# A change to a kernel

A Trainium2 kernel in raw Bass. Each change is traced through the code before it is run; then its result is given, and at the end why.

## The inputs

From the reference program:

~~~python
D_MODEL = 1024
BATCH = 1
SEQ = 1024
DEPTH = 1
DEC_BATCH = 8
DEC_SEQ = 4
PAST_LEN = 2048
PAGE_SIZE = 128
A_HEADS = 8
A_HD = 64
A_W = A_HEADS * A_HD
A_LORA_W = 64
A_LORA_A = 64
A_LORA_G = 128
LNX_EPS = 64e-5
L2_EPS = 1e-24
B_GROUPS = 4
B_GW = 128
B_W = B_GROUPS * B_GW
POOL_WINDOWS = (2, 4, 8, 16)
POOL_BUF = 15
C_HEADS = 8
C_HD = 64
C_W = C_HEADS * C_HD
C_KV = 2
C_HPG = C_HEADS // C_KV
C_KVW = C_KV * C_HD
CMP_BLOCK = 64
N_SEL = 16
WINDOW = 512
Q_BLOCK = 128
FORCE_SCORE = 1e4
NEG = -1e30
N_BUCKETS = 32
MAX_DIST = 128
N_MEM = 256
M_HEADS = 4
M_HD = 128
M_W = M_HEADS * M_HD
D_FF = 4 * D_MODEL
RMS_EPS = 1e-6
OFF_R = 0
OFF_WL = OFF_R + A_W
OFF_K = OFF_WL + A_LORA_W
OFF_V = OFF_K + A_W
OFF_AL = OFF_V + A_W
OFF_GL = OFF_AL + A_LORA_A
A_COLS = OFF_GL + A_LORA_G
OFF_POOL = A_COLS
OFF_Q = OFF_POOL + B_W
OFF_KV = OFF_Q + C_W
OFF_CG = OFF_KV + 6 * C_KVW
OFF_MG = OFF_CG + 3 * C_HEADS
N_IN = OFF_MG + 3 * D_MODEL
~~~

The reference program's inputs, by name, type and shape:

~~~text
x_prompt: float32 [1, 1024, 1024]
x_sample: float32 [8, 4, 1024]
state_rwkv: float32 [1, 8, 8, 64, 64]
state_shift: float32 [1, 8, 1792]
state_pool: float32 [1, 8, 15, 512]
cache_cmp_k: float32 [1, 160, 128, 2, 64]
cache_cmp_v: float32 [1, 160, 128, 2, 64]
cache_slc_k: float32 [1, 160, 128, 2, 64]
cache_slc_v: float32 [1, 160, 128, 2, 64]
cache_win_k: float32 [1, 8, 512, 2, 64]
cache_win_v: float32 [1, 8, 512, 2, 64]
cache_mem_k: float32 [1, 8, 256, 4, 128]
cache_mem_v: float32 [1, 8, 256, 4, 128]
page_table: int32 [8, 16]
mem_prompt: float32 [1, 256, 1024]
rel_bias: float32 [32, 8]
norm_mix_g: float32 [1, 1024]
w_in: float32 [1, 1024, 6680]
shift_mu: float32 [1, 1792]
rwkv_w0: float32 [1, 512]
rwkv_w2: float32 [1, 64, 512]
rwkv_a0: float32 [1, 512]
rwkv_a2: float32 [1, 64, 512]
rwkv_g2: float32 [1, 128, 512]
rwkv_kk: float32 [1, 512]
rwkv_ka: float32 [1, 512]
rwkv_rk: float32 [1, 8, 64]
rwkv_lnx_g: float32 [1, 512]
rwkv_lnx_b: float32 [1, 512]
pool_w: float32 [1, 4, 128, 128]
pool_scale: float32 [1, 512]
nsa_q_g: float32 [1, 64]
nsa_k_g: float32 [1, 3, 64]
w_br_a: float32 [1, 512, 1024]
w_br_b: float32 [1, 512, 1024]
w_br_c: float32 [1, 512, 1024]
w_out: float32 [1, 1024, 1024]
norm_memx_g: float32 [1, 1024]
norm_mem_g: float32 [1, 1024]
w_mq: float32 [1, 1024, 512]
w_mk: float32 [1, 1024, 512]
w_mv: float32 [1, 1024, 512]
mem_q_g: float32 [1, 128]
mem_k_g: float32 [1, 128]
w_mo: float32 [1, 512, 1024]
norm_ffn_g: float32 [1, 1024]
w_ff1: float32 [1, 1024, 4096]
w_ff2: float32 [1, 4096, 1024]
~~~

## The kernel

This version passes the check below. Parts that the changes do not touch are left out, as marked.

~~~python
from contextlib import ExitStack
import numpy as np
import concourse.bass as bass
from concourse import mybir
class Shared:
    pass
F32 = mybir.dt.float32
I32 = mybir.dt.int32
F32R = mybir.dt.float32r
ALU = mybir.AluOpType
ACT = mybir.ActivationFunctionType
AX = mybir.AxisListType
P = 128
D = 1024
KD = D // P
TP = 1024
DB, DT = 8, 4
TS = DB * DT
T = TP + TS
# ... lines 20 to 23 left out
NTI = TP // P
# ... lines 25 to 43 left out
B_R, B_K, B_V, B_WA, B_G, B_POOL, B_Q = 0, 4, 8, 12, 13, 14, 18
NSHIFT = 14
# ... lines 46 to 54 left out
def shape_constants():
    cols, sheets = {}, []
    def put(name, a):
        b = np.zeros((P, a.shape[1]), np.float32)
        b[:a.shape[0]] = a
        cols[name] = (sum(s.shape[1] for s in sheets), a.shape[1])
        sheets.append(b)
# ... lines 62 to 66 left out
    def chunk_masks(tag, n, levels, size):
        i, t = np.arange(n)[:, None], np.arange(n)[None, :]
        same = i // size == t // size
        put("strict" + tag, (same & (i < t)) * 1.0)
        put("incl" + tag, (same & (i <= t)) * 1.0)
        c = np.arange(32)[None, :]
        r = i % 32
        put("eye" + tag, (r == c) * 1.0)
        for l in range(levels):
# ... lines 76 to 83 stand in the diff
    put("edge", np.where(r[:, None] < r[None, :], 0.0, NEG))
    put("edgeT", np.where(r[None, :] < r[:, None], 0.0, NEG))
    put("own16", (r[:, None] // 16 == np.arange(8)[None, :]) * 1.0)
    put("rep16", (np.arange(16)[:, None] == r[None, :] % 16) * 1.0)
    m = np.zeros((P, 2))
    m[64, 0] = m[65, 1] = 1
    put("shiftrow", m)
    put("poolcnt", np.concatenate([np.repeat((1.0 / np.minimum(w, np.arange(16) + 1))[None], P, 0)
# ... lines 92 to 104 left out
    put("edgeS", np.where(np.arange(4)[None, :] <= t[:, None], NEG, 0.0))
    put("grp", (r[:, None] % 32 // 16 == np.arange(2)[None, :]) * 1.0)
    put("mhead", (r[:, None] % 32 // 4 == np.arange(4)[None, :]) * 1.0)
    put("heads4", ((r[:, None] // 16 == r[None, :] // 16) & (t[:, None] == t[None, :])) * 1.0)
    m = np.arange(-14, 16)
    put("cmask", (r[:, None] - 64 * m[None, :] - 63 >= 0) * 1.0)
    resident = sum(x.shape[1] for x in sheets)
# ... lines 112 to 118 stand in the diff
    ratio = np.log(np.maximum(n, 1) / 16) / np.log(8)
    bucket = np.where(n < 16, n, np.minimum(16 + (ratio * 16).astype(np.int64), 31))
    onehot = (bucket[None, :] == np.arange(32)[:, None]) & (dist >= 0)[None]
    onehot = np.concatenate([onehot, (dist < 0)[None]], 0)
    return cols, resident, np.concatenate(sheets, 1).astype(np.float32), keep.astype(np.float32), onehot.astype(np.float32)
CCOL, RESIDENT, SHEET, KEEP, ONEHOT = shape_constants()
def stage_load(nc, K):
    ctx = ExitStack()
    with ctx:
# ... lines 128 to 130 left out
        block = ctx.enter_context(nc.Block())
# ... lines 132 to 136 left out
        def _(e):
            e.dma_start(K.cst[:, :], K.d["sheet"][:, 0:RESIDENT]).then_inc(s_const, 16)
            e.dma_start(K.keep[:, :], K.d["keep"].partition_broadcast(P)).then_inc(s_const, 16)
# ... lines 140 to 176 left out
        def _(e):
            e.wait_ge(s_const, 48)
            ident = K.c("ident")
            e.wait_ge(s_prow, 16 * K.n_prow)
            e.transpose(K.ps[:, 4, 0:NPAR], prow[:, :], ident[0:NPAR, 0:NPAR]).then_inc(s_par, 1)
# ... lines 182 to 214 left out
def side_moves(block, K, name, moves):
    s_moved = K.sem(name + "_moved")
    @block.gpsimd
    def _(e):
        for dst, src in moves:
            e.dma_start(dst, src).then_inc(s_moved, 16)
        e.wait_ge(s_moved, 16 * len(moves))
def stage_rms(nc, K, name, src, hi, lo, gain, ntok, moves=()):
    nchunk = -(-ntok // NW)
    w = ntok // nchunk
    ctx = ExitStack()
# ... lines 226 to 228 left out
        block = ctx.enter_context(nc.Block())
# ... lines 230 to 276 left out
        def _(e):
            for m in range(nblk):
                e.activation(hi[:, m, :], src[:, m, :], ACT.Copy).then_inc(s_hi, 1)
        @block.vector
        def _(e):
            for m in range(nblk):
                e.wait_ge(s_hi, m + 1)
                e.tensor_tensor(lo[:, m, :], src[:, m, :], hi[:, m, :].bitcast(F32), ALU.subtract)
NRAW = 3
NSPL = 2
def weight_slots(nc, K, ctx, tag, kb, nraw=NRAW):
# ... lines 288 to 292 left out
    W.s_in = K.sems(tag + "_weights_in", nraw)
# ... lines 294 to 299 left out
    for src in pieces:
# ... lines 301 to 321 left out
def stage_proj_a(nc, K, xs, first, count, xh, xl, moves=()):
    ctx = ExitStack()
# ... lines 324 to 330 left out
        block = ctx.enter_context(nc.Block())
# ... lines 332 to 338 left out
        def _(e):
            for m in range(count):
                load_block(e, W, m, [K.d["w_in"][0, :, c0:c0 + w] for c0, w in BLOCKS[first + m]])
        @block.tensor
        def _(e):
            for m in range(count):
                e.wait_ge(W.s_lo, m + 1)
                if m >= 2:
                    e.wait_ge(s_raw, m - 1)
                product(e, K, W, m, xh, xl, 3 * (m % 2), range(KD)).then_inc(W.s_mm, 1)
# ... lines 349 to 398 left out
def stage_rwkv_prep(nc, K, xs, ld):
    KK, A, L = K.oA, K.oB, K.oC
    ctx = ExitStack()
    with ctx:
# ... lines 403 to 405 left out
        block = ctx.enter_context(nc.Block())
        s_w, s_th = K.sem("rw_lora_in"), K.sem("rw_tanh")
        s_z, s_sig = K.sem("rw_lora_product"), K.sem("rw_sigmoid")
# ... lines 409 to 411 left out
        def _(e):
            e.dma_start(w2[0:64, :], K.d["rwkv_w2"][0]).then_inc(s_w, 16)
            e.dma_start(w2[64:128, :], K.d["rwkv_a2"][0]).then_inc(s_w, 16)
        @block.scalar
        def _(e):
            e.activation(xs[0:64, B_WA, :], xs[0:64, B_WA, :], ACT.Tanh).then_inc(s_th, 1)
            for m in range(8):
                e.wait_ge(s_z, m + 1)
                dst = (ld if m < 4 else A)[:, m % 4, :].rearrange("p (c n) -> p c n", c=NC3)
# ... lines 421 to 475 left out
def stage_rwkv_scan(nc, K, xs, ld, tag, n, levels, nchunk, tbase, S0, mid):
    KK, B, L = K.oA, K.oB, K.oC
    sample = tag == "S"
    ctx = ExitStack()
    with ctx:
        C = 32
        FINE, COARSE = levels
        nb = n // C
        sb = lambda nm, sh: ctx.enter_context(nc.sbuf_tensor("sc" + tag + nm, sh, F32))
        D1, D2 = sb("D1", [P, 4, n]), sb("D2", [P, 4, n])
        EN = sb("EN", [P, 4, n])
        NB = min(2, nchunk)
        KtR2 = sb("KtR", [P, NB, 4, 2, n])
        Bt2, Kc2 = sb("Bt", [P, NB, 4, n]), sb("Kc", [P, NB, 4, n])
        fac = sb("fac", [P, NB, 4])
        BtT, KcT, VT = sb("BtT", [n, 512]), sb("KcT", [n, 512]), sb("VT", [n, 512])
        MT, RBT, NT, RKT = (sb(x, [n, 8, n]) for x in ("MT", "RBT", "NT", "RKT"))
        X, XT = (sb(x, [n, 8, C]) for x in ("X", "XT"))
        MD, Mn = sb("MD", [n, 8, C]), sb("Mn", [n, FINE, 8, C])
        T1 = sb("T1", [n, 8, 2 * C])
# ... lines 496 to 500 left out
        RH, SA = xs[0:n, B_WA, 0:512], xs[0:n, B_WA, 512:1024]
# ... lines 502 to 505 left out
        block = ctx.enter_context(nc.Block())
        sem = lambda nm: K.sem(f"sc{tag}_{nm}")
        s_d, s_e = sem("exponents"), sem("decays")
        s_prep = sem("operands")
        s_tr, s_trc = sem("turned"), sem("turned_copied")
        s_ab, s_msk = sem("scores"), sem("scores_masked")
        s_mn, s_t1, s_t1c, s_z, s_x = sem("level_masked"), sem("level_half"), sem("level_half_copied"), sem("level_step"), sem("inverse_updated")
        s_rh, s_rhc, s_sa, s_sac = sem("rhs"), sem("rhs_copied"), sem("corrections"), sem("corrections_copied")
        s_y, s_yc, s_st, s_stu = sem("outputs"), sem("outputs_copied"), sem("state_sum"), sem("state_updated")
        s_dg, s_md, s_zero = sem("blocks_unpacked"), sem("blocks_packed"), sem("inverse_zeroed")
        NST = FINE + COARSE
        ps = K.ps
        bank = lambda h: 2 * (h % 2) + h // 4
# ... lines 519 to 529 left out
        def _(e):
            def exponents(i):
                if sample:
                    e.tensor_copy(D1[:, :, :], L[:, :, tok(i)])
                else:
                    e.tensor_tensor(D1[:, :, :], L[:, :, tok(i)], mid_of(i), ALU.subtract)
                e.drain()
                e.tensor_tensor(D2[:, :, :], D1[:, :, :], ld[:, :, tok(i)], ALU.subtract).then_inc(s_d, 1)
# ... lines 538 to 556 left out
            for i in range(nchunk):
                KtR = KtR2[:, i % NB, :, :, :]
# ... lines 559 to 612 left out
                if sample:
                    e.drain()
                    bm = K.c("batch")[0:n, :].unsqueeze(2).to_broadcast([n, DB, 64])
                    for h in range(8):
# ... lines 617 to 621 left out
                        pp = 64 * (h % 2)
# ... lines 623 to 693 left out
        def _(e):
# ... lines 695 to 698 left out
            for i in range(nchunk):
# ... lines 700 to 702 left out
                for l in range(FINE):
                    e.tensor_tensor(Mn[:, l, :, :], MD[:, :, :], msk(f"lvl{l + 1}").to_broadcast([n, 8, C]),
                                    ALU.mult).then_inc(s_mn, 1)
        @block.tensor
        def _(e):
            ident = K.c("ident")
            for i in range(nchunk):
                e.wait_ge(s_prep, (2 if sample else 1) * (i + 1))
                KtR, Bt, Kc = KtR2[:, i % NB, :, :, :], Bt2[:, i % NB, :, :], Kc2[:, i % NB, :, :]
# ... lines 712 to 715 left out
                if i >= 1:
                    e.wait_ge(s_yc, i)
                for src, b0 in ((Bt, 0), (Kc, 4)):
                    if b0:
                        e.wait_ge(s_trc, 3 * i + 3)
                        if i >= 1:
                            e.wait_ge(s_stu, i)
                    for h in range(8):
                        pp = 64 * (h % 2)
                        e.matmul(ps[0:n, b0 + bank(h), 256 * pos(h):256 * pos(h) + 2 * n], src[pp:pp + 64, h // 2, :],
                                 KtR[pp:pp + 64, h // 2, :, :].rearrange("p z n -> p (z n)"), start=True, stop=True).then_inc(s_ab, 1)
                e.wait_ge(s_msk, 16 * i + 8)
                for h in range(8):
                    pp = 64 * (h % 2)
# ... lines 730 to 734 left out
                for l in range(NST):
                    if l < FINE:
                        e.wait_ge(s_mn, FINE * i + l + 1)
                    elif l == FINE + 1:
                        e.wait_ge(s_dg, i + 1)
                    for z in range(2):
# ... lines 741 to 753 left out
                        mm.then_inc(s_t1, 1)
                    for z in range(2):
# ... lines 756 to 773 left out
                        mm.then_inc(s_z, 1)
                e.wait_ge(s_x, 2 * (NST + 1) * (i + 1))
                e.wait_ge(s_msk, 16 * i + 16)
                for h in range(8):
                    pp, hh = 64 * (h % 2), h // 2
# ... lines 779 to 785 left out
                mm.then_inc(s_rh, 1)
                e.wait_ge(s_rhc, i + 1)
# ... lines 788 to 790 left out
                mm.then_inc(s_sa, 1)
                e.wait_ge(s_sac, i + 1)
                for h in range(8):
                    pp, hh = 64 * (h % 2), h // 2
# ... lines 795 to 802 left out
                mm.then_inc(s_y, 1)
                if sample:
                    for h in range(8):
                        pp = 64 * (h % 2)
                        e.wait_ge(s_sac, h + 2)
                        o = ps[pp:pp + 64, 4 + h % 2, :]
                        e.matmul(o, BtT[:, 64 * h:64 * h + 64], SAB[:, 0, :, :].rearrange("p b d -> p (b d)"), start=True, stop=False)
                        e.matmul(o, KcT[:, 64 * h:64 * h + 64], SAB[:, 1, :, :].rearrange("p b d -> p (b d)"), start=False, stop=True).then_inc(s_st, 1)
                else:
                    for h in range(8):
                        pp, hh = 64 * (h % 2), h // 2
                        o = ps[pp:pp + 64, 4, 64 * hh:64 * hh + 64]
# ... lines 815 to 820 stand in the diff
    nm = f"st{tag}{'i' if src is not None else 'o'}"
    with ctx:
        rows = ctx.enter_context(nc.sbuf_tensor(nm + "rows", [64, nb, 8, 64], F32))
        low = ctx.enter_context(nc.sbuf_tensor(nm + "low", [64, nb, 8, 64], F32)) if outs is not None else None
        block = ctx.enter_context(nc.Block())
        s_in, s_t, s_c = K.sem(nm + "_in"), K.sem(nm + "_turned"), K.sem(nm + "_copied")
        s_low, s_out = K.sem(nm + "_lowered"), K.out_sem(nm + "_stored")
        st4 = S0 if tag == "S" else S0[:, :, :].unsqueeze(2)
        if src is not None:
            @block.sync
            def _(e):
                e.dma_start(rows[:, :, :, :], src.rearrange("b h i j -> i b h j")).then_inc(s_in, 16)
            @block.tensor
            def _(e):
                e.wait_ge(s_in, 16)
# ... lines 836 to 842 left out
            def _(e):
                for b in range(nb):
                    e.wait_ge(s_t, b + 1)
                    for z in range(2):
                        e.tensor_copy(st4[64 * z:64 * z + 64, :, b, :],
                                      K.ps[0:64, b % 2, :].rearrange("p (c z d) -> p c z d", z=2, d=64)[:, :, z, :])
                    e.drain().then_inc(s_c, 1)
        else:
# ... lines 851 to 869 left out
            def _(e):
                e.wait_ge(s_c, nb)
                e.dma_start(outs.rearrange("b h i j -> i b h j"), rows[:, :, :, :]).then_inc(s_out, 16)
                e.wait_ge(s_out, 16)
def stage_rwkv_out(nc, K, xs):
    Y = K.oA
    ctx = ExitStack()
    with ctx:
# ... lines 878 to 882 left out
        block = ctx.enter_context(nc.Block())
# ... lines 884 to 887 left out
        bank = lambda z: K.ps[:, 3 * z:3 * z + 3, 0:NW]
        @block.sync
        def _(e):
            e.dma_start(g2[:, :], K.d["rwkv_g2"][0]).then_inc(s_w, 16)
            e.dma_start(spread[:, :], head_map(K, "H")).then_inc(s_w, 16)
        @block.scalar
        def _(e):
            e.activation(xs[:, B_G, :], xs[:, B_G, :], ACT.Sigmoid).then_inc(s_sg, 1)
# ... lines 896 to 972 left out
        def _(e):
            for dst, src in moves:
                e.dma_start(dst, src).then_inc(s_moved, 16)
            e.wait_ge(s_moved, 16 * len(moves))
def stage_tail_rows(nc, K, rows):
    ctx = ExitStack()
    with ctx:
        block = ctx.enter_context(nc.Block())
        s_t, s_c, s_out = K.sem("tail_turned"), K.sem("tail_copied"), K.out_sem("tail_stored")
        @block.tensor
        def _(e):
            for b in range(B_Q):
                mm = e.transpose(K.ps[0:TAIL, b // 4, P * (b % 4):P * (b % 4) + P], K.utail[:, b, :], K.c("ident"))
            mm.then_inc(s_t, 1)
        @block.vector
        def _(e):
            e.wait_ge(s_t, 1)
            e.tensor_copy(rows[:, :, :].rearrange("p b n -> p (b n)"),
                          K.ps[0:TAIL, 0:5, :].rearrange("p a n -> p (a n)")[:, 0:B_Q * P]).then_inc(s_c, 1)
        pieces = [(b, at, c0, w) for b in range(NSHIFT) for at, (c0, w) in zip((0, 64), BLOCKS[b])]
        K.tail_stores = 2 * len(pieces) + 2 + DB
        @block.sync
        def _(e):
            e.dma_start(K.d["s_state_pool"][0, :, 0:15 - DT, :], K.d["state_pool"][0, :, DT:15, :]).then_inc(s_out, 16)
            e.wait_ge(s_c, 1)
            for b, at, c0, w in pieces:
                e.dma_start(K.d["p_state_shift"][0, :, c0:c0 + w], rows[14:15, b, at:at + w]).then_inc(s_out, 16)
# ... lines 1000 to 1008 left out
def stage_pool(nc, K, up):
    ctx = ExitStack()
    with ctx:
        sb = lambda nm, sh: ctx.enter_context(nc.sbuf_tensor("po_" + nm, sh, F32))
        srow = sb("state", [DB * 15, 512])
# ... lines 1014 to 1017 left out
        block = ctx.enter_context(nc.Block())
        s_in, s_t, s_cp, s_c2 = K.sem("po_in"), K.sem("po_turned"), K.sem("po_extended"), K.sem("po_state_copied")
        s_d, s_z, s_w = K.sem("po_differences"), K.sem("po_mapped"), K.sem("po_scaled")
        @block.sync
        def _(e):
            e.dma_start(srow[:, :], K.d["state_pool"][0].rearrange("b t n -> (b t) n")).then_inc(s_in, 16)
            e.dma_start(pw[:, :, :], K.d["pool_w"][0].rearrange("g c n -> c g n")).then_inc(s_in, 16)
# ... lines 1025 to 1076 left out
    ctx = ExitStack()
# ... lines 1078 to 1081 left out
        block = ctx.enter_context(nc.Block())
        s_map = K.sem(name + "_map_in")
        @block.sync
        def _(e):
            e.dma_start(spread[:, :], head_map(K, heads)).then_inc(s_map, 16)
# ... lines 1087 to 1090 left out
        def _(e):
            for c in range(4):
                if c >= 2:
                    e.wait_ge(s_sum, c - 1)
                e.activation(sq[:, c % 2, :], q[:, c, :], ACT.Square).then_inc(s_sq, 1)
            e.wait_ge(s_me, 1)
            e.activation(rt[:, :], rt[:, :], ACT.Sqrt).then_inc(s_rt, 1)
# ... lines 1098 to 1127 left out
    ctx = ExitStack()
# ... lines 1129 to 1132 left out
        block = ctx.enter_context(nc.Block())
        s_in, s_hi, s_lo, s_mm, s_cp = K.sems("kv_w_in", 2), K.sem("kv_high"), K.sem("kv_low"), K.sem("kv_product"), K.sem("kv_copied")
# ... lines 1135 to 1137 left out
        def _(e):
            for q in range(8):
                z, k = q // 4, 2 * (q % 4)
                if q >= 2:
                    e.wait_ge(s_lo, q - 1)
                e.dma_start(raw[:, q % 2, :, :], K.d["w_in"][0, P * k:P * k + 2 * P, OFF_KV + HW * z:OFF_KV + HW * z + HW]
                            .rearrange("(k p) n -> p k n", p=P)).then_inc(s_in[q % 2], 16)
# ... lines 1145 to 1175 left out
        def _(e):
            for q in range(8):
                e.wait_ge(s_hi, q + 1)
                k = 2 * (q % 4)
                e.tensor_tensor(wl[:, k:k + 2, :], raw[:, q % 2, :, :], wh[:, k:k + 2, :].bitcast(F32), ALU.subtract).then_inc(s_lo, 1)
def stage_kv_norm(nc, K, kvt):
    ctx = ExitStack()
# ... lines 1183 to 1186 left out
        block = ctx.enter_context(nc.Block())
        s_g = K.sem("kv_gain_in")
        names = ("cmp_k", "cmp_v", "slc_k", "slc_v", "win_k", "win_v")
        K.kv_stores = 6 + 4 + 2 + 2 * DB
        s_v, s_r, s_k, s_out = K.sem("kv_mean"), K.sem("kv_rooted"), K.sem("kv_normed"), K.out_sem("kv_stored")
# ... lines 1192 to 1240 left out
    ctx = ExitStack()
# ... lines 1242 to 1245 left out
        block = ctx.enter_context(nc.Block())
        s_in, s_ms, s_mm, s_c, s_d, s_t, s_fl = (K.sem("bi_" + x) for x in (
            "in", "neg_set", "spread", "copied", "stored", "tiles_in", "tiles_flipped"))
# ... lines 1249 to 1262 left out
        def _(e):
            e.wait_ge(s_d, 16)
            v = K.bvec.tensor
            for h in range(8):
                e.dma_start(cb[:, h, :], bass.AP(tensor=v, offset=h * BVL + REV + 63 - 64 * 14 - P + 1, ap=[[1, P], [64, 30]]),
                            allow_slow_non_contiguous=True).then_inc(s_t, 16)
# ... lines 1269 to 1290 left out
    ctx = ExitStack()
# ... lines 1292 to 1295 left out
        block = ctx.enter_context(nc.Block())
# ... lines 1297 to 1325 left out
        def _(e):
            e.memset(va[:, :, :, :, 64:65], 1.0)
            for z in range(2):
                e.tensor_copy(va[:, z, :, :, 0:64], kvt[:, 0:NTI, 384 + 256 * z:512 + 256 * z].rearrange("p i (g d) -> p i g d", g=2))
# ... lines 1330 to 1376 left out
def stage_nsa_prompt(nc, K, qT, kvt, kcd, va, vbd, kh, kl, near, nearT, cb):
# ... lines 1378 to 1420 left out
    ctx = ExitStack()
    with ctx:
        sb = lambda nm, sh, d=F32: ctx.enter_context(nc.sbuf_tensor("np_" + nm, sh, d))
# ... lines 1424 to 1428 left out
        mx, nm = sb("maxes", [P, 2, 4, 2, 3]), sb("negmax", [P, 2, 4, 2])
        co = sb("coef", [P, 2, 4])
        sc, cT = sb("cmp_scores", [P, 8, 16]), sb("cmpT", [P, 2, P])
        cm, cs = sb("cmp_max", [P, 8]), sb("cmp_sum", [P, 8])
        block = ctx.enter_context(nc.Block())
# ... lines 1434 to 1439 left out
        def _(e):
            ident = K.c("ident")
            done = {"turn": 0, "shift": 0}
            def look(u, c):
                i, g = units[u]
                form, a, pieces = looks(u)[c]
                C = cbase[u] + c
# ... lines 1447 to 1543 left out
        def _(e):
# ... lines 1545 to 1550 left out
            def see(u, c):
                i, g = units[u]
                form, a, pieces = looks(u)[c]
                C = cbase[u] + c
# ... lines 1555 to 1735 left out
        def _(e):
            e.wait_ge(K.out_sem("kv_stored"), 16 * K.kv_stores)
            e.wait_ge(K.out_sem("tail_stored"), 16 * K.tail_stores)
# ... lines 1739 to 1745 left out
        def _(e):
            v = K.bvec.tensor
            for t in range(DT):
                r = slice(t, P, DT)
                e.dma_start(bias[r, 0:SS], bass.AP(tensor=v, offset=REV - PAST - t, ap=[[0, 4], [BVL, 8], [1, SS]])).then_inc(s_b, 16)
                e.dma_start(bias[r, SS:SS + SWN], bass.AP(tensor=v, offset=REV - 512 - t, ap=[[0, 4], [BVL, 8], [1, SWN]])).then_inc(s_b, 16)
# ... lines 1752 to 1779 left out
        s_in = K.sem("pi_pages_in")
        @block.sync
        def _(e):
            for b in range(DB):
                e.dma_start(pages[:, b:b + 1], bass.AP(tensor=K.d["page_table"].tensor, offset=NPG * b, ap=[[1, NPG], [0, 8], [1, 1]]),
                            allow_slow_non_contiguous=True).then_inc(s_in, 16)
        @block.vector
        def _(e):
            e.wait_ge(s_in, 16 * DB)
            e.tensor_scalar(idx[:, :], pages[:, :], 8.0, K.c("eighth"), ALU.mult, ALU.add)
def gather(e, dst, cache, idx, b):
    rows = cache[0].rearrange("g (e s) h d -> (g e) (s h d)", s=SLOTS)
    return e.indirect_dma_start(dst, None, rows, bass.IndirectOffsetOnAxis(ap=idx[:, b:b + 1], axis=0))
def stage_sample_scores(nc, K, Qbd, bias, S, vcb, ksn, kwn, idx, KT):
    ctx = ExitStack()
    with ctx:
        sb = lambda nm, sh: ctx.enter_context(nc.sbuf_tensor("ss_" + nm, sh, F32))
# ... lines 1797 to 1799 left out
        block = ctx.enter_context(nc.Block())
        s_c, s_k, s_wk = (K.sems("ss_" + x, 2) for x in ("means_in", "keys_in", "window_in"))
        s_t, s_tc = K.sem("ss_turned"), K.sem("ss_turned_copied")
# ... lines 1803 to 1819 left out
        def _(e):
            for b in range(DB):
                if b >= 2:
                    e.wait_ge(s_t, NTG * (b - 1))
                e.dma_start(wk[:, b % 2, :, :], K.d["cache_win_k"][0, b].rearrange("(i p) g d -> p i (g d)", p=P)).then_inc(s_wk[b % 2], 16)
# ... lines 1825 to 1924 left out
    ctx = ExitStack()
    with ctx:
        sb = lambda nm, sh: ctx.enter_context(nc.sbuf_tensor("sx_" + nm, sh, F32))
        nm, sm, rc = sb("negmax", [P, 2, 3]), sb("sums", [P, 2, 3]), sb("rec", [P, 2, 3])
        pc, sc, s1, s2 = sb("pc", [P, SCM]), sb("score", [P, 33]), sb("left", [P, 33]), sb("left2", [P, 33])
        m1, m2 = sb("top", [P, 8]), sb("top2", [P, 8])
        block = ctx.enter_context(nc.Block())
# ... lines 1932 to 1972 left out
        def _(e):
            for q in range(2):
                for n, z in enumerate((2, 1, 0)):
                    lo, hi = RNG[z]
                    e.wait_ge(s_mx, 3 * q + n + 1)
                    e.activation(S[:, q, lo:hi], S[:, q, lo:hi], ACT.Exp, bias=nm[:, q, z:z + 1], accum_out=sm[:, q, z:z + 1])
                    e.drain().then_inc(s_ex, 1)
        @block.tensor
        def _(e):
            for q in range(2):
                e.wait_ge(s_pc, q + 1)
                e.matmul(K.ps[:, q, 0:SCM], K.c("heads4"), pc[:, :], start=True, stop=True).then_inc(s_sc, 1)
def stage_sample_values(nc, K, S, coef, vcb, vnew, idx):
    ctx = ExitStack()
    NB4 = 20
    with ctx:
        sb = lambda nm, sh: ctx.enter_context(nc.sbuf_tensor("sv_" + nm, sh, F32))
# ... lines 1990 to 1994 left out
        block = ctx.enter_context(nc.Block())
        s_pgs, s_wv = K.sems("sv_pages_in", 3), K.sems("sv_window_in", 2)
        s_t, s_tc, s_used, s_o, s_oc, s_ot, s_fin = (K.sem("sv_" + x) for x in (
            "turned", "turned_copied", "values_used", "values", "combined", "out_turned", "out_copied"))
        @block.gpsimd
        def _(e):
            for b in range(DB):
                if b >= 3:
                    e.wait_ge(s_used, b - 2)
                gather(e, sv[:, b % 3, :], K.d["cache_slc_v"], idx, b).then_inc(s_pgs[b % 3], 16)
        @block.sync
        def _(e):
            for b in range(DB):
                if b >= 2:
                    e.wait_ge(s_used, b - 1)
                e.dma_start(wv[:, b % 2, :, :], K.d["cache_win_v"][0, b].rearrange("(i p) g d -> p i (g d)", p=P)).then_inc(s_wv[b % 2], 16)
# ... lines 2011 to 2082 left out
    ctx = ExitStack()
# ... lines 2084 to 2087 left out
        block = ctx.enter_context(nc.Block())
        s_bin = K.sems("me_branch_in", 2)
        s_b, s_sg, s_h = K.sem("me_branch_product"), K.sem("me_gate_sigmoid"), K.sem("me_weighted")
# ... lines 2091 to 2144 left out
    ctx = ExitStack()
    with ctx:
        W = weight_slots(nc, K, ctx, tag, kb)
        block = ctx.enter_context(nc.Block())
        s_out = K.sem(tag + "_taken")
        c3 = lambda ap: ap.rearrange("p (c n) -> p c n", c=NC3)
        bank = lambda m: K.ps[:, 3 * (m % 2):3 * (m % 2) + 3, 0:NW]
        @block.sync
        def _(e):
            for m in range(nblk):
                load_block(e, W, m, [w(m)])
        @block.tensor
        def _(e):
            for m in range(nblk):
                e.wait_ge(W.s_lo, m + 1)
                if m >= 2:
                    e.wait_ge(s_out, m - 1)
                product(e, K, W, m, rh, rl, 3 * (m % 2), range(kb)).then_inc(W.s_mm, 1)
        @block.scalar
        def _(e):
            for m in range(nblk):
                high_block(e, W, m, m // NRAW + 1)
# ... lines 2167 to 2178 left out
def stage_ffn(nc, K, xh, xl, x):
# ... lines 2180 to 2191 left out
    ctx = ExitStack()
    with ctx:
        W = weight_slots(nc, K, ctx, "ff", KD)
        hh = ctx.enter_context(nc.sbuf_tensor("ff_hidden_high", [P, RING, T], F32R))
        hl = ctx.enter_context(nc.sbuf_tensor("ff_hidden_low", [P, RING, T], F32R))
        act = ctx.enter_context(nc.sbuf_tensor("ff_act", [P, 2, T], F32))
        block = ctx.enter_context(nc.Block())
# ... lines 2199 to 2201 left out
        bank = lambda n: K.ps[:, 3 * (n % 2):3 * (n % 2) + 3, 0:NW]
# ... lines 2203 to 2280 left out
    ctx = ExitStack()
    with ctx:
        rows = ctx.enter_context(nc.sbuf_tensor("ml_rows", [P, 2, D], F32))
        block = ctx.enter_context(nc.Block())
        s_in, s_t, s_c = K.sem("ml_in"), K.sem("ml_turned"), K.sem("ml_copied")
        @block.sync
        def _(e):
            e.dma_start(rows[:, :, :], K.d["mem_prompt"][0].rearrange("(i p) d -> p i d", p=P)).then_inc(s_in, 16)
        @block.tensor
        def _(e):
            e.wait_ge(s_in, 16)
            for i in range(2):
                for k in range(KD):
                    mm = e.transpose(K.ps[:, 2 * i + k // 4, P * (k % 4):P * (k % 4) + P], rows[:, i, P * k:P * k + P], K.c("ident"))
                mm.then_inc(s_t, 1)
        @block.vector
        def _(e):
            for i in range(2):
                e.wait_ge(s_t, i + 1)
                for z in range(2):
                    e.tensor_copy(mT[:, 4 * z:4 * z + 4, P * i:P * i + P], K.ps[:, 2 * i + z, :].rearrange("p (k n) -> p k n", k=4))
def stage_mem_kv(nc, K, mh, ml, mkT, mv):
    ctx = ExitStack()
    with ctx:
        sb = lambda nm, sh: ctx.enter_context(nc.sbuf_tensor("mk_" + nm, sh, F32))
# ... lines 2306 to 2309 left out
        block = ctx.enter_context(nc.Block())
        s_in, s_g, s_mm, s_c, s_v, s_r, s_k, s_t, s_hi, s_lo = (K.sem("mk_" + x) for x in (
            "w_in", "gain_in", "product", "copied", "mean", "rooted", "normed", "turned", "high", "low"))
        s_out = K.out_sem("mk_stored")
# ... lines 2314 to 2369 left out
def stage_mem_prompt(nc, K, q, mkT, mv, o):
    SC = P ** -0.5
    ctx = ExitStack()
    with ctx:
        sb = lambda nm, sh: ctx.enter_context(nc.sbuf_tensor("mp_" + nm, sh, F32))
        Pr = sb("probs", [P, 2, 4, 256])
        nm, sm = sb("negmax", [P, 2, 4]), sb("sums", [P, 2, 4])
        PT = sb("probsT", [P, 8, P])
        block = ctx.enter_context(nc.Block())
        s_s, s_mx, s_ex, s_pr, s_t, s_tc, s_o, s_oc = (K.sem("mp_" + x) for x in (
# ... lines 2380 to 2383 left out
        def _(e):
            def scores(i):
# ... lines 2386 to 2442 left out
def stage_mem_sample(nc, K, q, o):
    SC = P ** -0.5
    ctx = ExitStack()
    with ctx:
        sb = lambda nm, sh: ctx.enter_context(nc.sbuf_tensor("ms_" + nm, sh, F32))
        kb, vb = sb("k", [P, 2, 2, 512]), sb("v", [P, DB, 2, 512])
        KT = sb("KT", [P, 2, 1024])
        Q = sb("Q", [P, 4, DB, 32])
        Pr, PT = sb("probs", [P, 256]), sb("probsT", [P, 2, P])
        nm, sm = sb("negmax", [P, 1]), sb("sums", [P, 1])
        o1 = sb("o1", [P, P])
        block = ctx.enter_context(nc.Block())
        s_k, s_v = K.sems("ms_keys_in", 2), K.sem("ms_values_in")
        s_q, s_t, s_tc, s_s, s_mx, s_ex, s_pr, s_pt, s_ptc, s_o, s_oc, s_ot, s_oe = (K.sem("ms_" + x) for x in (
# ... lines 2457 to 2468 left out
        def _(e):
            ident = K.c("ident")
# ... lines 2471 to 2542 left out
def stage_store(nc, K, x):
    ctx = ExitStack()
    with ctx:
        rows = ctx.enter_context(nc.sbuf_tensor("so_rows", [P, 3, D], F32))
        block = ctx.enter_context(nc.Block())
        s_t, s_a, s_v = K.sem("so_turned"), K.sem("so_copied_act"), K.sem("so_copied_dve")
        s_out = [K.out_sem(f"so_stored{z}") for z in range(3)]
# ... lines 2550 to 2560 left out
        def _(e):
            for i in range(NTI + 1):
                n = P if i < NTI else TS
                e.wait_ge(s_t, i + 1)
                if i >= 3:
                    e.wait_ge(s_out[i % 3], 16 * (i // 3))
                e.activation(rows[0:n, i % 3, 0:512], K.ps[0:n, 2 * (i % 2), :], ACT.Copy).then_inc(s_a, 1)
        @block.vector
        def _(e):
            for i in range(NTI + 1):
                n = P if i < NTI else TS
                e.wait_ge(s_t, i + 1)
                if i >= 3:
                    e.wait_ge(s_out[i % 3], 16 * (i // 3))
                e.tensor_copy(rows[0:n, i % 3, 512:1024], K.ps[0:n, 2 * (i % 2) + 1, :]).then_inc(s_v, 1)
        @block.sync
        def _(e):
            for i in range(NTI + 1):
                e.wait_ge(s_a, i + 1)
                e.wait_ge(s_v, i + 1)
                if i < NTI:
                    e.dma_start(K.d["y_prompt"][0, P * i:P * i + P, :], rows[:, i % 3, :]).then_inc(s_out[i % 3], 16)
                else:
                    e.dma_start(K.d["y_sample"].rearrange("b t d -> (b t) d"), rows[0:TS, i % 3, :]).then_inc(s_out[i % 3], 16)
            for z in range(3):
                e.wait_ge(s_out[z], 48)
# ... lines 2587 to 2589 left out
        def _(e):
            e.memset(tile[:, :, :], 0.0)
def build(nc, aps):
    with ExitStack() as ctx:
# ... lines 2594 to 2598 left out
        def sem(name):
            K.live.append(nc.alloc_semaphore(name))
            return K.live[-1]
# ... lines 2602 to 2628 left out
        flat = lambda t: t[:, :, :].rearrange("p k n -> p (k n)")
        with nc.sbuf_tensor("keep", [P, T], F32) as K.keep, nc.sbuf_tensor("xs", [P, NSHIFT, T], F32) as xs:
            xh, xl = on_slab("xn_h", 0, KD, F32R), on_slab("xn_l", KD, KD, F32R)
            with nc.sbuf_tensor("xT", [P, KD, T], F32) as K.xT:
                stage_load(nc, K)
                stage_rms(nc, K, "mix", K.xT, xh, xl, "norm_mix_g", T, ((K.x_dram, flat(K.xT)),))
            stage_proj_a(nc, K, xs, 0, NSHIFT, xh, xl, ((K.xh_dram, flat(xh)), (K.xl_dram, flat(xl))))
            ld = on_slab("ld", 12, 4)
# ... lines 2637 to 2643 stand in the diff
                stage_rwkv_scan(nc, K, xs, ld, "S", TS, (1, 0), 1, TP, stS, None)
                stage_rwkv_states(nc, K, "S", stS, None, K.d["s_state_rwkv"][0])
            stage_rwkv_out(nc, K, xs)
        reuse_semaphores()
        with ExitStack() as c1:
            s1 = lambda name, shape: c1.enter_context(nc.sbuf_tensor(name, shape, F32))
            kvt = s1("kvt", [P, NTI + 1, KVG])
# ... lines 2651 to 2693 left out
        with nc.sbuf_tensor("h_h", [P, KD, T], F32R) as hh, nc.sbuf_tensor("h_l", [P, KD, T], F32R) as hl:
# ... lines 2695 to 2752 left out
~~~

## The check

Each version is built for the chip and then run in the instruction-level simulator with its race detector on. The run must end, and the outputs must be finite and agree with the reference within bounds. A version can fail by a data race, a semaphore race, a deadlock, NaN or inf, wrong values, a read of memory that it has not written, or a refusal by the build. The simulator fills memory that was never written with NaN and refuses most reads of bytes that still belong to an earlier tile.

## Change 1, to the kernel above

~~~diff
--- before.py
+++ after.py
@@ -76,8 +76,14 @@
             s = 1 << l
             put(f"lvl{l}" + tag, ((r // (2 * s) == c // (2 * s)) & (c // s % 2 == 1) & (r // s % 2 == 0)) * 1.0)
         put("low0" + tag, ((c // 2 == r // 2) & (r % 2 == 1) & (c % 2 == 0)) * 1.0)
-    chunk_masks("P", 128, 5, 128)
     chunk_masks("S", TS, 2, DT)
+    i, t = r[:, None] % 64, np.arange(64)[None, :]
+    put("pairQ", np.concatenate([(i < t) * 1.0, (i <= t) * 1.0], 1))
+    put("eyeQ", (i == t) * 1.0)
+    for l in range(6):
+        s = 1 << l
+        put(f"lvl{l}Q", ((i // (2 * s) == t // (2 * s)) & (t // s % 2 == 1) & (i // s % 2 == 0)) * 1.0)
+    put("low0Q", ((t // 2 == i // 2) & (i % 2 == 1) & (t % 2 == 0)) * 1.0)
     i = np.arange(TS)
     put("batch", (i[:, None] // DT == np.arange(DB)[None, :]) * 1.0)
     put("batchcol", np.repeat(np.kron(np.eye(DB), np.ones((1, DT))).reshape(1, -1), P, 0))
@@ -112,7 +118,7 @@
     for name, m in late:
         put(name, m)
     keep = np.ones((1, T))
-    keep[0, 0:TP:P] = 0
+    keep[0, 0:TP:64] = 0
     keep[0, TP:T:DT] = 0
     dist = REV - np.arange(BVL)
     n = np.maximum(dist, 0)
@@ -815,6 +821,329 @@
                         e.matmul(o, BtT[:, 64 * h:64 * h + 64], SA[:, 64 * h:64 * h + 64], start=True, stop=False)
                         mm = e.matmul(o, KcT[:, 64 * h:64 * h + 64], VT[:, 64 * h:64 * h + 64], start=False, stop=True)
                     mm.then_inc(s_st, 1)
+def stage_rwkv_prompt(nc, K, xs, ld, S0):
+    KK, B, L = K.oA, K.oB, K.oC
+    n, LV = 64, 5
+    NCH = TP // n
+    ctx = ExitStack()
+    with ctx:
+        sb = lambda nm, sh: ctx.enter_context(nc.sbuf_tensor("rs_" + nm, sh, F32))
+        D1, D2, EN = sb("D1", [P, 4, 2 * n]), sb("D2", [P, 4, 2 * n]), sb("EN", [P, 4, 2 * n])
+        KtR = sb("KtR", [P, 3, 4, 2, 2 * n])
+        Bt, Kc = sb("Bt", [P, 2, 4, 2 * n]), sb("Kc", [P, 2, 4, 2 * n])
+        fac = sb("fac", [P, 4, NCH])
+        BK, VT = sb("BtT_KcT", [P, 3, 2, 4, n]), sb("VT", [P, 3, 4, n])
+        MR, NR = sb("M_RB", [P, 3, 4, 2, n]), sb("N_RK", [P, 3, 4, 2, n])
+        XX = sb("X_XT", [P, 2, 2, 4, n])
+        Mn = sb("Mn", [P, 2, LV, 4, n])
+        T1, RH, SA, S1 = sb("T1", [P, 4, n]), sb("RH", [P, 4, n]), sb("SA", [P, 4, n]), sb("S1", [P, 4, n])
+        block = ctx.enter_context(nc.Block())
+        sem = lambda nm: K.sem("rs_" + nm)
+        s_d, s_e, s_prep, s_fd, s_f = sem("exponents"), sem("decays"), sem("operands"), sem("chunk_decay"), sem("chunk_factor")
+        s_t1, s_bt, s_t2, s_vt = sem("BK_turned"), sem("BK_copied"), sem("V_turned"), sem("V_copied")
+        s_sb, s_mb, s_sk, s_mk = sem("B_scores"), sem("B_masked"), sem("K_scores"), sem("K_masked")
+        s_mp, s_mn, s_xi, s_xu = sem("XT_begun"), sem("level_masked"), sem("X_begun"), sem("X_updated")
+        s_h, s_tc, s_z = sem("level_half"), sem("level_half_copied"), sem("level_step")
+        s_rh, s_rhc, s_sa, s_sac = sem("rhs"), sem("rhs_copied"), sem("corrections"), sem("corrections_copied")
+        s_st, s_stu, s_y, s_yc = sem("state_sum"), sem("state_updated"), sem("outputs"), sem("outputs_copied")
+        ps = K.ps
+        states = (S0, S1)
+        heads = [(64 * (h % 2), h // 2) for h in range(8)]
+        def quarter(b, z):
+            return ps[:, b, 256 * z:256 * z + 256].rearrange("p (h c) -> p h c", h=4)
+        @block.tensor
+        def _(e):
+            ident = K.c("ident")
+            def turn_operands(c):
+                e.wait_ge(s_prep, c // 2 + 1)
+                if c >= 1:
+                    e.wait_ge(s_vt, c)
+                    e.wait_ge(s_xi, c)
+                cs = slice(n * (c % 2), n * (c % 2) + n)
+                for z, src in enumerate((Bt, Kc)):
+                    for pp, hp in heads:
+                        mm = e.matmul(ps[pp:pp + 64, 2, 256 * z + n * hp:256 * z + n * hp + n], src[pp:pp + 64, c // 2 % 2, hp, cs],
+                                      ident[pp:pp + 64, pp:pp + 64], start=True, stop=True)
+                mm.then_inc(s_t1, 1)
+            def scores(c, src, s_out):
+                cs = slice(n * (c % 2), n * (c % 2) + n)
+                for pp, hp in heads:
+                    mm = e.matmul(ps[pp:pp + 64, 3, 128 * hp:128 * hp + 128], src[pp:pp + 64, c // 2 % 2, hp, cs],
+                                  KtR[pp:pp + 64, c // 2 % 3, hp, :, cs], start=True, stop=True)
+                mm.then_inc(s_out, 1)
+            def turn_values(c):
+                e.wait_ge(s_bt, c + 1)
+                cs = slice(n * (c % 2), n * (c % 2) + n)
+                for pp, hp in heads:
+                    e.matmul(ps[pp:pp + 64, 2, n * hp:n * hp + n], xs[pp:pp + 64, B_V + hp, n * c:n * c + n], ident[pp:pp + 64, pp:pp + 64],
+                             start=True, stop=True)
+                for pp, hp in heads:
+                    mm = e.matmul(ps[pp:pp + 64, 2, 256 + n * hp:256 + n * hp + n], KtR[pp:pp + 64, c // 2 % 3, hp, 0, cs],
+                                  Bt[pp:pp + 64, c // 2 % 2, hp, cs], start=True, stop=True)
+                mm.then_inc(s_t2, 1)
+            def level_half(c, l):
+                if l == 0:
+                    e.wait_ge(s_xi, c + 1)
+                    if c >= 1:
+                        e.wait_ge(s_xu, LV * c)
+                        e.wait_ge(s_tc, LV * c)
+                else:
+                    e.wait_ge(s_xu, LV * c + l)
+                e.wait_ge(s_mn, LV * c + l + 1)
+                for pp, hp in heads:
+                    mm = e.matmul(ps[pp:pp + 64, 0, n * hp:n * hp + n], Mn[pp:pp + 64, c % 2, l, hp, :], XX[pp:pp + 64, c % 2, 0, hp, :],
+                                  start=True, stop=True)
+                mm.then_inc(s_h, 1)
+            def level_step(c, l):
+                e.wait_ge(s_tc, LV * c + l + 1)
+                for pp, hp in heads:
+                    if l < LV - 1:
+                        e.matmul(ps[pp:pp + 64, 1, n * hp:n * hp + n], XX[pp:pp + 64, c % 2, 1, hp, :], T1[pp:pp + 64, hp, :], start=True, stop=True)
+                    mm = e.matmul(ps[pp:pp + 64, 1, 256 + n * hp:256 + n * hp + n], T1[pp:pp + 64, hp, :], XX[pp:pp + 64, c % 2, 1, hp, :],
+                                  start=True, stop=True)
+                mm.then_inc(s_z, 1)
+            def rhs(c):
+                e.wait_ge(s_vt, c + 1)
+                e.wait_ge(s_mk, c + 1)
+                if c >= 1:
+                    e.wait_ge(s_yc, c)
+                    e.wait_ge(s_stu, c)
+                cs = slice(n * (c % 2), n * (c % 2) + n)
+                for pp, hp in heads:
+                    o = ps[pp:pp + 64, 4, n * hp:n * hp + n]
+                    e.matmul(o, NR[pp:pp + 64, c % 3, hp, 0, :], VT[pp:pp + 64, c % 3, hp, :], start=True, stop=False)
+                    mm = e.matmul(o, KtR[pp:pp + 64, c // 2 % 3, hp, 0, cs], states[c % 2][pp:pp + 64, hp, :], start=False, stop=True)
+                mm.then_inc(s_rh, 1)
+            def corrections(c):
+                e.wait_ge(s_rhc, c + 1)
+                e.wait_ge(s_xu, LV * c + LV)
+                for pp, hp in heads:
+                    mm = e.matmul(ps[pp:pp + 64, 4, 256 + n * hp:256 + n * hp + n], XX[pp:pp + 64, c % 2, 1, hp, :], RH[pp:pp + 64, hp, :],
+                                  start=True, stop=True)
+                mm.then_inc(s_sa, 1)
+            def state(c):
+                e.wait_ge(s_sac, c + 1)
+                for pp, hp in heads:
+                    o = ps[pp:pp + 64, 5, n * hp:n * hp + n]
+                    e.matmul(o, BK[pp:pp + 64, c % 3, 1, hp, :], VT[pp:pp + 64, c % 3, hp, :], start=True, stop=False)
+                    mm = e.matmul(o, BK[pp:pp + 64, c % 3, 0, hp, :], SA[pp:pp + 64, hp, :], start=False, stop=True)
+                mm.then_inc(s_st, 1)
+            def outputs(c):
+                cs = slice(n * (c % 2), n * (c % 2) + n)
+                for pp, hp in heads:
+                    o = ps[pp:pp + 64, 4, n * hp:n * hp + n]
+                    e.matmul(o, states[c % 2][pp:pp + 64, hp, :], KtR[pp:pp + 64, c // 2 % 3, hp, 1, cs], start=True, stop=False)
+                    e.matmul(o, VT[pp:pp + 64, c % 3, hp, :], NR[pp:pp + 64, c % 3, hp, 1, :], start=False, stop=False)
+                    mm = e.matmul(o, SA[pp:pp + 64, hp, :], MR[pp:pp + 64, c % 3, hp, 1, :], start=False, stop=True)
+                mm.then_inc(s_y, 1)
+            for s in range(-1, NCH + 1):
+                level, chain, begin = 0 <= s < NCH, s >= 1, s + 1 < NCH
+                if level:
+                    level_half(s, 0)
+                if begin:
+                    turn_operands(s + 1)
+                if chain:
+                    rhs(s - 1)
+                if level:
+                    level_step(s, 0)
+                if begin:
+                    if s >= 0:
+                        e.wait_ge(s_mk, s + 1)
+                    scores(s + 1, Bt, s_sb)
+                if level:
+                    level_half(s, 1)
+                if chain:
+                    corrections(s - 1)
+                if level:
+                    level_step(s, 1)
+                if begin:
+                    turn_values(s + 1)
+                if level:
+                    level_half(s, 2)
+                if chain:
+                    state(s - 1)
+                if level:
+                    level_step(s, 2)
+                if begin:
+                    e.wait_ge(s_mb, s + 2)
+                    scores(s + 1, Kc, s_sk)
+                if level:
+                    level_half(s, 3)
+                if chain:
+                    outputs(s - 1)
+                if level:
+                    level_step(s, 3)
+                    level_half(s, 4)
+                    level_step(s, 4)
+        @block.vector
+        def _(e):
+            both = lambda nm: K.c(nm).unsqueeze(1)
+            def exponents(p):
+                ts = slice(2 * n * p, 2 * n * p + 2 * n)
+                mid = L[:, :, 2 * n * p + n // 2 - 1:2 * n * p + 2 * n:n]
+                if p >= 1:
+                    e.wait_ge(s_prep, p)
+                for q in range(4):
+                    mm = e.tensor_tensor(D1[:, q, :].rearrange("p (z t) -> p z t", z=2), L[:, q, ts].rearrange("p (z t) -> p z t", z=2),
+                                         mid[:, q, :].unsqueeze(2).to_broadcast([P, 2, n]), ALU.subtract)
+                e.drain()
+                e.tensor_tensor(D2[:, :, :], D1[:, :, :], ld[:, :, ts], ALU.subtract).then_inc(s_d, 1)
+            def operands(p):
+                ts = slice(2 * n * p, 2 * n * p + 2 * n)
+                e.wait_ge(s_e, p + 1)
+                if p >= 3:
+                    e.wait_ge(s_y, 2 * p - 4)
+                if p >= 2:
+                    e.wait_ge(s_sk, 2 * p - 2)
+                    e.wait_ge(s_t2, 2 * p - 2)
+                e.tensor_tensor(KtR[:, p % 3, :, 0, :], KK[:, :, ts], D2[:, :, :], ALU.mult)
+                e.tensor_tensor(KtR[:, p % 3, :, 1, :], xs[:, B_R:B_R + 4, ts], D1[:, :, :], ALU.mult)
+                e.tensor_tensor(Bt[:, p % 2, :, :], B[:, :, ts], EN[:, :, :], ALU.mult)
+                e.tensor_tensor(Kc[:, p % 2, :, :], xs[:, B_K:B_K + 4, ts], EN[:, :, :], ALU.mult)
+                e.drain().then_inc(s_prep, 1)
+            def mask_scores(c, dst, s_in, s_out):
+                e.wait_ge(s_in, c + 1)
+                if c >= 3:
+                    e.wait_ge(s_y, c - 2)
+                e.scalar_tensor_tensor(dst[:, c % 3, :, :, :].rearrange("p h z c -> p h (z c)"), ps[:, 3, :].rearrange("p (h c) -> p h c", h=4), 3e38,
+                                       both("pairQ").to_broadcast([P, 4, 2 * n]), ALU.min, ALU.mult).then_inc(s_out, 1)
+            def begin_inverse(c):
+                b = c % 2
+                e.wait_ge(s_t2, c + 1)
+                if c >= 2:
+                    e.wait_ge(s_sa, c - 1)
+                e.scalar_tensor_tensor(XX[:, b, 0, :, :], quarter(2, 1), 3e38, both("low0Q").to_broadcast([P, 4, n]), ALU.min, ALU.mult)
+                e.wait_ge(s_mp, c + 1)
+                e.drain()
+                x = XX[:, b, :, :, :].rearrange("p z h c -> p (z h) c")
+                e.tensor_tensor(x, both("eyeQ").to_broadcast([P, 8, n]), x, ALU.subtract).then_inc(s_xi, 1)
+            def update(c, l):
+                b = c % 2
+                e.wait_ge(s_z, LV * c + l + 1)
+                if l < LV - 1:
+                    x = XX[:, b, :, :, :].rearrange("p z h c -> p (z h c)")
+                    e.tensor_tensor(x, x, ps[:, 1, :], ALU.subtract).then_inc(s_xu, 1)
+                else:
+                    x = XX[:, b, 1, :, :]
+                    e.tensor_tensor(x, x, quarter(1, 1), ALU.subtract).then_inc(s_xu, 1)
+                e.drain()
+            def copy_corrections(c):
+                e.wait_ge(s_sa, c + 1)
+                if c >= 1:
+                    e.wait_ge(s_y, c)
+                e.tensor_copy(SA[:, :, :], quarter(4, 1)).then_inc(s_sac, 1)
+            def update_state(c):
+                old, new = states[c % 2], states[(c + 1) % 2]
+                e.wait_ge(s_st, c + 1)
+                if c >= 1:
+                    e.wait_ge(s_y, c)
+                else:
+                    e.wait_ge(s_f, 1)
+                e.tensor_tensor(new[:, :, :], old[:, :, :], quarter(5, 0), ALU.add)
+                e.drain()
+                e.tensor_tensor(new[:, :, :], new[:, :, :], fac[:, :, c:c + 1].to_broadcast([P, 4, n]), ALU.mult).then_inc(s_stu, 1)
+            exponents(0)
+            e.tensor_tensor(fac[:, :, :], L[:, :, n - 1:TP:n], L[:, :, n // 2 - 1:TP:n], ALU.subtract)
+            e.drain()
+            e.tensor_tensor(fac[:, :, 0:NCH - 1], fac[:, :, 0:NCH - 1], L[:, :, n + n // 2 - 1:TP:n], ALU.add)
+            e.drain().then_inc(s_fd, 1)
+            operands(0)
+            for s in range(-1, NCH + 1):
+                level, chain, begin = 0 <= s < NCH, s >= 1, s + 1 < NCH
+                pair = s // 2 + 1 if s >= 0 and s % 2 == 0 and s // 2 + 1 < NCH // 2 else None
+                if pair is not None:
+                    exponents(pair)
+                if level:
+                    update(s, 0)
+                if begin:
+                    mask_scores(s + 1, MR, s_sb, s_mb)
+                if level:
+                    update(s, 1)
+                if chain:
+                    copy_corrections(s - 1)
+                if level:
+                    update(s, 2)
+                if chain:
+                    update_state(s - 1)
+                if begin:
+                    mask_scores(s + 1, NR, s_sk, s_mk)
+                if level:
+                    update(s, 3)
+                if begin:
+                    begin_inverse(s + 1)
+                if pair is not None:
+                    operands(pair)
+                if level:
+                    update(s, 4)
+        @block.scalar
+        def _(e):
+            def decays(p):
+                e.wait_ge(s_d, p + 1)
+                e.activation(EN[:, :, :], D1[:, :, :], ACT.Exp, scale=-1.0)
+                e.drain()
+                e.activation(D1[:, :, :], D1[:, :, :], ACT.Exp)
+                e.activation(D2[:, :, :], D2[:, :, :], ACT.Exp)
+                e.drain().then_inc(s_e, 1)
+            def copy_half(c, l):
+                e.wait_ge(s_h, LV * c + l + 1)
+                if LV * c + l >= 1:
+                    e.wait_ge(s_z, LV * c + l)
+                e.activation(T1[:, :, :], quarter(0, 0), ACT.Copy).then_inc(s_tc, 1)
+            def copy_operands(c):
+                e.wait_ge(s_t1, c + 1)
+                if c >= 3:
+                    e.wait_ge(s_st, c - 2)
+                e.activation(BK[:, c % 3, :, :, :].rearrange("p z h c -> p (z h c)"), ps[:, 2, :], ACT.Copy).then_inc(s_bt, 1)
+            def copy_values(c):
+                e.wait_ge(s_t2, c + 1)
+                if c >= 3:
+                    e.wait_ge(s_y, c - 2)
+                e.activation(VT[:, c % 3, :, :], quarter(2, 0), ACT.Copy).then_inc(s_vt, 1)
+            def copy_rhs(c):
+                e.wait_ge(s_rh, c + 1)
+                if c >= 1:
+                    e.wait_ge(s_sa, c)
+                e.activation(RH[:, :, :], quarter(4, 0), ACT.Copy, scale=-1.0).then_inc(s_rhc, 1)
+            def copy_outputs(c):
+                e.wait_ge(s_y, c + 1)
+                e.activation(KK[:, :, n * c:n * c + n], quarter(4, 0), ACT.Copy).then_inc(s_yc, 1)
+            decays(0)
+            e.wait_ge(s_fd, 1)
+            e.activation(fac[:, :, :], fac[:, :, :], ACT.Exp).then_inc(s_f, 1)
+            for s in range(-1, NCH + 1):
+                level, chain, begin = 0 <= s < NCH, s >= 1, s + 1 < NCH
+                if level:
+                    copy_half(s, 0)
+                if begin:
+                    copy_operands(s + 1)
+                if chain:
+                    copy_rhs(s - 1)
+                if level:
+                    copy_half(s, 1)
+                if begin:
+                    copy_values(s + 1)
+                if level:
+                    copy_half(s, 2)
+                if s >= 0 and s % 2 == 0 and s // 2 + 1 < NCH // 2:
+                    decays(s // 2 + 1)
+                if level:
+                    copy_half(s, 3)
+                if chain:
+                    copy_outputs(s - 1)
+                if level:
+                    copy_half(s, 4)
+        @block.gpsimd
+        def _(e):
+            for c in range(NCH):
+                b = c % 2
+                e.wait_ge(s_mb, c + 1)
+                if c >= 2:
+                    e.wait_ge(s_sa, c - 1)
+                    e.wait_ge(s_h, LV * (c - 1))
+                e.tensor_tensor(XX[:, b, 1, :, :], MR[:, c % 3, :, 0, :], K.c("lvl0Q").unsqueeze(1).to_broadcast([P, 4, n]), ALU.mult).then_inc(s_mp, 1)
+                for l in range(LV):
+                    e.tensor_tensor(Mn[:, b, l, :, :], MR[:, c % 3, :, 0, :], K.c(f"lvl{l + 1}Q").unsqueeze(1).to_broadcast([P, 4, n]),
+                                    ALU.mult).then_inc(s_mn, 1)
 def stage_rwkv_states(nc, K, tag, S0, src, outs):
     nb = DB if tag == "S" else 1
     ctx = ExitStack()
@@ -2637,7 +2966,7 @@
             stage_rwkv_prep(nc, K, xs, ld)
             with nc.sbuf_tensor("stP", [P, 4, 64], F32) as stP:
                 stage_zero(nc, stP)
-                stage_rwkv_scan(nc, K, xs, ld, "P", 128, (4, 2), NTI, 0, stP, 63)
+                stage_rwkv_prompt(nc, K, xs, ld, stP)
                 stage_rwkv_states(nc, K, "P", stP, None, K.d["p_state_rwkv"][0])
             with nc.sbuf_tensor("stS", [P, 4, DB, 64], F32) as stS:
                 stage_rwkv_states(nc, K, "S", stS, K.d["state_rwkv"][0], None)
~~~

### Trace

1. Hunks in order.
 - Masks: `chunk_masks("P", 128, 5, 128)` goes. `pairQ` (128 columns), `eyeQ` (64), `lvl0Q`..`lvl5Q` (64 each) and `low0Q` (64) come in.
 - `keep` is zeroed every 64 tokens.
 - New `stage_rwkv_prompt`: 16 chunks of 64, heads on partition halves, PSUM banks 0 to 5, about 28 `rs_` semaphores, and SBUF rings of depth 2 or 3.
 - `build` calls it in place of the "P" scan.

2. Masks. `r` is used before `edge`, and lines 76 to 83 all stand in the diff, so `r` comes from lines 62 to 66. The hunk rebinds `t`, which `edgeS` and `heads4` use later. Where that `t` is set is left out, and no verdict rests on it. The columns go from 128+128+32+160+32 = 480 to 128+64+384+64 = 640, so 640 bytes more.

3. Space. New tensors per partition: D1, D2, EN 6144; KtR 12288; Bt and Kc 8192; fac 256; BK 6144; VT 3072; MR and NR 12288; XX 4096; Mn 10240; the last four 4096. The sum is 66816. The printed old "P" tensors come to about 54304, with lines 496 to 500 left out. The growth is at most about 12 KiB. The residents (`utail`, the sheet width) are not all printed, so the total cannot be formed and some risk stays.

4. Algebra. Scores give out[i,t] with i the token of `Bt`; `pairQ` keeps i<t, then i<=t. XT starts as eye minus `lvl0Q`·M. X starts as eye minus `low0Q` times `quarter(2, 1)`, whose product has `KtR` as lhsT and so is M transposed. `level_half` gives T1 = NᵀX. `level_step` gives XNᵀX and its transpose, each subtracted. Blocks grow 2, 4, 8, 16, 32, 64 through `lvl1Q`..`lvl5Q`, which is LV = 5. The last level updates only XT, which `corrections` reads.

5. State scaling. `mid` is L at token 31 of each chunk: 128p+31 and 128p+95, two values. `fac[c]` is exp(Lend − Lmid + next Lmid). The slice 95:1024:64 has 15 elements and matches `0:NCH - 1`. The last chunk adds none and leaves the true state. After chunk 15, `states[16 % 2]` is `S0`, which is what the store stage receives. The `keep` reset at 64 agrees with this.

6. Banks 0 and 1. `level_half(c, l)` for l>=1 waits `s_xu` at 5c+l, reached after `s_z`, itself after `s_tc`, so both banks are drained. At l=0 it waits `s_xu` and `s_tc` at 5c. T1 is rewritten only after `e.wait_ge(s_z, LV * c + l)`.

7. Bank 2. `turn_operands(c)` waits `s_vt` c and `s_xi` c, so both readers of the previous chunk are done. `turn_values` waits `s_bt` c+1. Can ACT `copy_values` and DVE `begin_inverse` read bank 2 together? For c>=1, `begin_inverse(s+1)` follows `update(s, 2)`, whose `s_z` needs `s_tc` from `copy_half(s, 2)`, issued after `copy_values(s+1)` on ACT's strict FIFO.
 For c=0 there is no level, so only `s_t2` >= 1 gates both. DVE must first meet `s_sk` 1, after eight further matmuls, and then do a mask pass, while ACT has one 256-column copy. That separates them in time, but no semaphore orders them. The Trainium skill's PSUM page counts overlapping ScalarE and VectorE reads of one bank and quadrant as collisions. This is a read against a read, with no bytes at stake unless they truly overlap; it stays as a residual risk.

8. Banks 3, 4, 5. `scores(s+1, Bt)` waits `s_mk` s+1 and the `Kc` scores wait `s_mb` s+2. In bank 4, `rhs(c)` waits `s_yc` c; `corrections` waits `s_rhc`; `outputs` comes after `state`, which waited `s_sac`. For bank 5, `rhs(c)` waits `s_stu` c before `state(c)` rewrites it. Each accumulation group closes before the next `start=True` in its quadrants. The two row tiles write different quadrants (output partitions 0–63 and 64–127), so the collision rule for row tiles is not met.

9. SBUF rings.
 - `KtR[p % 3]`: last reader is outputs(2p−5), covered by `s_y` 2p−4.
 - `Bt` and `Kc`: chunks up to 2p−3, covered by `s_sk` and `s_t2` 2p−2.
 - `BK`: `s_st` c−2. `VT`, `MR`, `NR`: `s_y` c−2. GpSimd's reads of MR are included, because `level_half` waited every `s_mn`.
 - XX[b]: `s_sa` c−1 on both writers. Mn[b]: `s_h` 5(c−1), exactly the end of chunk c−2.
 - RH: `s_sa` c. SA: `s_y` c. States: `s_y` c before `update_state(c)`.
 - D1, D2, EN: `s_prep` p, then `s_d`, then `s_e`.

10. Same-engine reads after writes. D1 to D2, the two `fac` steps, EN before D1 is overwritten, and the two steps of `update_state` each have `e.drain()` between. In `begin_inverse` the drain stands before the in-place subtract, and `s_mp` brings in GpSimd's half.

11. Progress. At s=−1, PE turns chunk 0, makes the B scores, turns V, then waits `s_mb` 1, which DVE's first mask gives. At s=0, `scores(1, Bt)` needs `s_mk` 1, already given. At s=1, `turn_operands(2)` needs `s_prep` 2, from `operands(1)` in DVE stage 0. At a middle stage the ACT order half0, operands, rhs, half1, values, half2, decays, half3, outputs, half4 follows PE's order; DVE's mask of MR needs `s_y` s−1, from the previous stage. GpSimd at c=2 needs `s_sa` 1, from PE stage 1 before DVE's `begin_inverse(2)`. At s=16 only the chain for chunk 15 remains, with all inputs counted to 16. No cycle appears.

12. Legality. `KtR[..., hp, :, cs]` is a 2×64 moving pattern into 128 contiguous columns. Partitions come from dim 0. The DVE mask reads one PSUM input and one SBUF input, and GpSimd touches SBUF only. Y goes into `KK` after `s_y`, when `operands` has long read that pair.

13. Weighing. No certain fault was found. The riskiest new access is the in-place XX write shared by GpSimd and DVE, closed by `e.wait_ge(s_mp, c + 1)` and `e.wait_ge(s_sa, c - 1)`. What remains is the first-chunk read pair on bank 2, the unformed space total, and the rebound `t`. The forecast is that the version passes.

Verdict before the run: it passes the check (chance of passing: 75 in 100).

### Result

The version failed with a data race.

~~~text
PsumBankConflict: PSUM bank conflict (core 0): DVE READ(ps) and the earlier Activation READ(ps) both use PSUM bank 2, partitions 0-31, and nothing orders them: the earlier instruction is Activation instruction #157 and engine DVE is only synchronized with Activation instructions through #156.
Prior Instruction I-6734 : ACT Activation wait:S[rs_V_turned]>=1 out=[dt.float32@rs_VT_set:[[768, 128], [1, 256]]] in=[dt.float32@ps_set+1024:[[4096, 128], [1, 256]], 0, 1, 0] func=ActivationFunctionType.Copy  update:S[rs_V_copied]++1
Current Instruction I-6067 : DVE TensorScalarPtr wait:S[rs_V_turned]>=1 out=[dt.float32@rs_X_XT_set:[[1024, 128], [1, 256]]] in=[dt.float32@ps_set+1280:[[4096, 128], [1, 256]], 300000000000000000000000000000000000000, dt.float32@cst_set+1280:[[2395, 128], [0, 4], [1, 64]]] op0=AluOpType.min reverse0=False op1=AluOpType.mult reverse1=False apply_transpose=False is_tensor_scalar_addr=False is_scalar_tensor_tensor=True is_tensor_tensor_scan=False negate_second_output=False 
~~~

## Trying a fix

Step 7 found it: for c=0, ACT `copy_values` (`ps_set+1024`) and DVE `begin_inverse` (`ps_set+1280`) both wait only `rs_V_turned` >= 1 and read bank 2. Activation #157 posts `rs_V_copied`; DVE knows only #156. `begin_inverse(c)` must wait `s_vt` c+1; later chunks are already ordered.

~~~diff
--- before.py
+++ after.py
@@ -1010,4 +1010,5 @@
             def begin_inverse(c):
                 b = c % 2
+                e.wait_ge(s_vt, c + 1)
                 e.wait_ge(s_t2, c + 1)
                 if c >= 2:
~~~

The wait puts DVE's bank 2 read after ACT's copy for every chunk. `copy_values(c)` needs only `s_t2` c+1 and an old `s_y`, and ACT reaches it without `s_xi` c+1, so no cycle forms. No tensor or semaphore is added. Banks 0, 1, 3, 4 and 5 have ordered readers when recounted. What remains is a later fault hidden by this early stop, in values or accuracy of the new stage. Chance of passing: 84 in 100.

The patched version passed the check.

The run confirms the cause for the check: with `e.wait_ge(s_vt, c + 1)` added, the whole kernel passes, though the patched version was not run on a chip. This is a cure. It gives up only the chance for the two bank 2 reads of chunk 0 to run together, which the rule forbids. For later chunks the order was already there. No second printed place needs the same wait.

## Why change 1 failed

The deciding rule is in the Trainium skill's PSUM page: two engines may not access one bank and quadrant at once, reads against reads and disjoint columns included. The stage is new, so no earlier order protected these lines; from chunk 1 on the level chain supplies it, and chunk 0 has no level.

On a chip, an overlap would raise `PSUM_COLLISION` and mostly spoil the reads. Eight matmuls and a mask usually lie between the two accesses, so whether they overlap is not settled (not run).

The trace in hindsight. Step 7 went wrong. It found the exact pair and wrote "That separates them in time, but no semaphore orders them", then kept it as "a residual risk". It let likely spacing stand in for an order, though it had cited the page that counts such reads as collisions. The check asks for an order and not for an actual overlap.

The printed code was enough. At s=−1 `level` is false. Of VectorE's waits before the read, `s_sb`, `s_sk` and `s_t2` are raised by TensorE, and `s_e` by ScalarE before its copy of the values. None follows `copy_values(0)`, so the failure was certain to a checker of order.

Step 13 then named the XX write as riskiest, although its two waits close it, and forecast a pass over an open pair. The recounted sizes in steps 2 and 3 hold: 640 mask bytes, 66816 and 54304.

To carry over. When a software-pipelined kernel lets ScalarE and VectorE read one PSUM bank in the same quadrant, even at different columns, find the semaphore that orders them on the prologue trip as well, where the steady-state chain is absent. Expected timing does not replace it.
